# A change to a kernel

A Trainium2 kernel in Tile for eight cores. Each change is traced through the code before it is run; then its result is given, and at the end why.

## The inputs

From the reference program:

~~~python
D_MODEL = 2048
BATCH = 1
SEQ = 256
DEPTH = 2
GRID_W = 64
CTX_LEN = 256
N_MIXERS = 2
N_ATTN_LAYERS = (DEPTH + N_MIXERS - 1) // N_MIXERS
N_FOURIER_LAYERS = DEPTH // N_MIXERS
HEAD_DIM = 64
VALUE_DIM = 2 * HEAD_DIM
N_HEADS = D_MODEL // VALUE_DIM
Q_WIDTH = N_HEADS * 2 * HEAD_DIM
ATTN_WIDTH = N_HEADS * VALUE_DIM
ATTN_SCALE = HEAD_DIM ** -0.5
Q_BLOCK = 128
ROPE_THETA = 10000.0
ROPE_FREQS = HEAD_DIM // 4
FOURIER_GROUPS = 8
FOURIER_WIDTH = D_MODEL
FOURIER_GROUP_DIM = FOURIER_WIDTH // FOURIER_GROUPS
FFN_HIDDEN = ((8 * D_MODEL // 3 + 255) // 256) * 256
RMS_EPS = 1e-6
kernel_name = 'hybrid_diffattn_fnet_dit_trunk'
_drawn_inputs = setup_float32
def setup_float32(seed: int = 0) -> dict:
    key = jax.random.key(0)
    ks = jax.random.split(key, 16)
    nrm = jax.random.normal
    D = D_MODEL
    return {
        'x': nrm(ks[0], (BATCH, SEQ, D), jnp.float32),
        'c': nrm(ks[1], (BATCH, D), jnp.float32),
        'ctx': nrm(ks[2], (BATCH, CTX_LEN, D), jnp.float32),
        'c_ctx': nrm(ks[3], (D,), jnp.float32),
        'mod_w': nrm(ks[4], (DEPTH, D, 6 * D), jnp.float32) * (0.5 * D ** -0.5),
        'mod_b': 0.01 * nrm(ks[5], (DEPTH, 6 * D), jnp.float32),
        'norm_g': 1.0 + 0.05 * nrm(ks[6], (DEPTH, 4, D), jnp.float32),
        'ffn_w_gu': nrm(ks[7], (DEPTH, D, 2 * FFN_HIDDEN), jnp.float32) * D ** -0.5,
        'ffn_w_down': nrm(ks[8], (DEPTH, FFN_HIDDEN, D), jnp.float32) * FFN_HIDDEN ** -0.5,
        'attn_w_qkv': nrm(ks[9], (N_ATTN_LAYERS, D, 2 * Q_WIDTH + ATTN_WIDTH), jnp.float32) * D ** -0.5,
        'attn_w_o': nrm(ks[10], (N_ATTN_LAYERS, ATTN_WIDTH, D), jnp.float32) * ATTN_WIDTH ** -0.5,
        'attn_lambda': 0.1 * nrm(ks[11], (N_ATTN_LAYERS, 4, HEAD_DIM), jnp.float32),
        'attn_subln_g': 1.0 + 0.05 * nrm(ks[12], (N_ATTN_LAYERS, VALUE_DIM), jnp.float32),
        'four_w_in': nrm(ks[13], (N_FOURIER_LAYERS, D, FOURIER_WIDTH), jnp.float32) * D ** -0.5,
        'four_w_out': nrm(ks[14], (N_FOURIER_LAYERS, FOURIER_WIDTH, D), jnp.float32) * FOURIER_WIDTH ** -0.5,
    }
def setup_float32(seed=0):
    import zlib
    import numpy as np
    out = dict(_drawn_inputs(seed))
    spreads = {}
    factors = {}
    for name, (base, spread) in spreads.items():
        noise = np.random.default_rng([zlib.crc32(name.encode()), seed]).standard_normal(out[name].shape)
        drawn = base * np.exp(spread * noise) if base else spread * noise
        out[name] = __import__('jax').numpy.asarray(drawn.astype(out[name].dtype))
    for name, factor in factors.items():
        out[name] = (out[name] * factor).astype(out[name].dtype)
    return out
def setup_inputs():
    return {k: jnp.asarray(v).astype(jnp.bfloat16) for k, v in setup_float32(0).items()}
~~~

## The kernel

This version passes the check below. Parts that the changes do not touch are left out, as marked.

~~~python
import math
from contextlib import ExitStack
import numpy as np
import ml_dtypes
from concourse import mybir
import concourse.bass as bass
D = 2048
EPS = 1e-6
GROUPS = [list(range(8))]
def input_shard_spec():
    c = ("core_a", "core_b", "hbm")
    return {
        "norm_g": (None, None, c),
# ... lines 14 to 18 left out
def _tables():
    bf = ml_dtypes.bfloat16
# ... lines 21 to 27 left out
    rope = np.stack([np.cos(ang), np.sin(ang)], 1).astype(np.float32)
# ... lines 29 to 41 left out
    cs = np.concatenate([np.cos(th), np.sin(th), -np.sin(th)], 1) / 16
    dft = cs.reshape(2, 128, 768).transpose(1, 0, 2).copy().astype(bf)
    return consts, rope, dft, sel
def kernel(tc, ins, outs):
    nc = tc.nc
    bf = mybir.dt.bfloat16
# ... lines 48 to 50 left out
    AX = mybir.AxisListType
    ET = mybir.EngineType
    out = outs[0]
    SQD = math.sqrt(D)
# ... lines 55 to 57 left out
    rope_d = nc.inline_tensor(rope_np, name="k_rope")
    dft_d = nc.inline_tensor(dft_np, name="k_dft")
    sel_d = nc.inline_tensor(sel_np, name="k_sel")
    pid = nc.sync.partition_id()
    pida = nc.scalar.partition_id()
    def gate(inst, on):
        if on is not None:
            tc.add_manual_dep(
                inst.ins,
                on.ins.name,
                mybir.DependencyInfo(mybir.DependencyClass.Sync, mybir.DependencyReason.DATA),
                reason="order",
            )
    with ExitStack() as es:
        wp = es.enter_context(tc.sbuf_pool(name="w", bufs=7))
        cp = es.enter_context(tc.sbuf_pool(name="c", bufs=1))
        wk = es.enter_context(tc.sbuf_pool(name="wk", bufs=2))
        ap_ = es.enter_context(tc.sbuf_pool(name="act", bufs=1))
        pm = es.enter_context(tc.psum_pool(name="pm", bufs=8))
# ... lines 77 to 80 left out
        def load(t, src, on=None, eng=None):
            i = (eng or nc.sync).dma_start(out=t, in_=src)
            gate(i, on)
            if eng is None:
                if len(inflight) >= 4:
                    gate(i, inflight[-4])
                inflight.append(i)
            return i
        def dyn(src, c, s, lo, n):
            return src.rearrange("(k p) (s c) -> p k s c", p=128, c=c)[:, :, s, bass.ds(pid * (c // 8) + lo, n)]
        def load_k(w, src, on=None, parts=4):
            n = 16 // parts
            return [load(w[:, i * n : i * n + n], src[:, i * n : i * n + n], on) for i in range(parts)]
        def pe_tr(dst, src):
            nc.tensor.transpose(dst, src, ident)
        HB = [ap_.tile([128, 2, 8, 256], bf, name=f"hb{j}") for j in range(3)]
        hall = [HB[m // 2][:, m % 2] for m in range(6)]
        zbuf = ap_.tile([128, 2, 8, 256], bf, name="zbuf")
        sta = cp.tile([128, 4, 2, 8, 4], f32, name="sta")
# ... lines 100 to 102 left out
        cc = es.enter_context(tc.collective(
            replica_groups=GROUPS,
            shared_outs=[b[:] for b in HB] + [zbuf[:], sta[:], mm_[:], rmsall[:]], sems=50))
        nsent = [0]
        def send(dst, src, on=None):
            sem = cc.sems[nsent[0]]
            nsent[0] += 1
            inc = cc.remote_dma_broadcast_einops(dst, src, remote_sem=sem, repeat="R p f -> S p R f")
            gate(cc.last_trigger, on)
            cc.wait_inc(sem, inc, acquire=[dst])
        xin = wk.tile([128, 1024], bf, name="xin", tag="k2", bufs=4)
        dummy = cp.tile([1, 2], f32, name="dummy")
        nc.vector.memset(dummy[:], 0.0)
        nc.scalar.activation(dummy[:, 0:1], dummy[:, 1:2], ACT.Square)
        for w, nm, eng, pd in ((0, "x", None, pid), (1, "ctx", nc.scalar, pida)):
            for hf in range(2):
                load(xin[64 * hf + 32 * w : 64 * hf + 32 * w + 32, :],
                     ins[nm][0, bass.ds(pd * 32, 32), 1024 * hf : 1024 * hf + 1024], eng=eng)
        modw = {}
        def load_mod(i, s, on=None, parts=4):
            modw[i, s] = wtile()
            return load_k(modw[i, s], dyn(ins["mod_w"][i], 2048, s, 0, 256), on, parts)
        load_mod(0, 1)
        load_mod(0, 0)
        cst = cp.tile([128, 384], bf, name="cst")
        selt = cp.tile([128, 128], f32, name="selt")
        load(selt[:], sel_d[:, :], eng=nc.scalar)
        load(cst[:], consts_d[:, :], eng=nc.scalar)
# ... lines 131 to 139 stand in the diff
        ss = cp.tile([128, 2], f32, name="ss")
# ... lines 141 to 150 stand in the diff
        sse = cp.tile([128, 1], f32, name="sse")
        nc.vector.tensor_scalar(sse[:], ssp[:], D * EPS, None, ALU.add)
        r0 = cp.tile([128, 1], f32, name="r0")
        nc.gpsimd.tensor_tensor(r0[:], sse[:], mhalf[:, 0:1], ALU.pow)
        xs = wk.tile([128, 1024], bf, name="xs", tag="k2", bufs=4)
# ... lines 156 to 161 stand in the diff
        nc.scalar.activation(cth[:], vt_ps[:, 0:32], ACT.Tanh, scale=0.5)
        nc.vector.tensor_scalar(cth[:], cth[:], 0.5, 0.5, ALU.mult, ALU.add)
        cT = cp.tile([128, 32], bf, name="cT")
        nc.vector.tensor_tensor(cT[:], cth[:], vt_ps[:, 0:32], ALU.mult)
        vt = cp.tile([128, 41], f32, name="vt")
        nc.vector.tensor_copy(vt[:], vt_ps[:, 32:73])
        def g_own(i, n):
# ... lines 169 to 177 stand in the diff
        nc.scalar.activation(xpay[1][:], tpv[:, 1], ACT.Copy)
        def mod_thunks(i, s):
            ps = pm.tile([128, 2, 2], f32, name="mod_ps", tag="ps")
            w = modw[i, s]
            def mm(q, k):
                nc.tensor.matmul(ps[:, q, :], lhsT=w[:, k, 128 * q : 128 * q + 128], rhs=cT[:, k::16],
# ... lines 184 to 190 left out
        def mod_scale(dst, i, s, gi, j=0, ps=None):
            ps = ps if ps is not None else mod_mm(i, s)
            t = cp.tile([128, 2], f32, name=f"ms{i}{s}{j}")
            nc.vector.scalar_tensor_tensor(t[:], ps[:, :, j], 1.0, b_own(i, s), ALU.add, ALU.add)
            nc.vector.scalar_tensor_tensor(dst, t[:], SQD, g_own(i, gi), ALU.mult, ALU.mult)
            return ps
        def mod_shift(dst, i, s, ps=None):
            ps = ps if ps is not None else mod_mm(i, s)
            return ps, nc.vector.tensor_tensor(dst, ps[:, :, 0], b_own(i, s), ALU.add)
        def mod_gate(i, s, gi, ps=None):
# ... lines 201 to 203 left out
            nc.vector.tensor_tensor(t[:], ps[:, :, 0], b_own(i, s), ALU.add)
            nc.vector.scalar_tensor_tensor(a[:], t[:], SQD, g_own(i, gi), ALU.mult, ALU.mult)
            return a
        def weave(main, small, every=1, at=0):
            o, it = [], iter(small)
            for i, f in enumerate(main):
                o.append(f)
                if i >= at and (i - at) % every == 0:
                    g = next(it, None)
                    if g is not None:
                        o.append(g)
# ... lines 215 to 218 left out
        p_sh, _ = mod_shift(pay0[:, 2:4], 0, 0)
        last0 = nc.vector.tensor_tensor(pay0[:, 6:8], p_sh[:, :, 1], b_own(0, 0), ALU.add)
        wq, wk_, wv = wtile(), wtile(), wtile()
        qkv = ins["attn_w_qkv"][0]
        wqs = dyn(qkv, 2048, 0, 0, 256)
        load(wq[:, 0:4], wqs[:, 0:4], xready)
# ... lines 225 to 230 stand in the diff
        hTc = wtile()
        nc.gpsimd.memset(hTc[:, 0, 0:1], 0.0)
        send(xal, xpay[0][:].rearrange("p h j t -> p (h j t)"))
        send(m0, pay0[:])
        send(rmsall[:], rms0[:])
        send(xacv, xpay[1][:].rearrange("p h j t -> p (h j t)"), on=dk[0])
        load_k(wv, dyn(qkv, 2048, 2, 0, 256))
# ... lines 238 to 245 stand in the diff
            load_mod(0, s)
        wo = wtile()
        load_k(wo, ins["attn_w_o"][0].rearrange("(k p) n -> p k n", p=128))
        def load_gu(i, lo, n):
            gu = []
            for s in range(2):
                w = ap_.tile([128, 16, n], bf, name=f"gu{lo}", tag=f"gu{lo}", bufs=2)
                load_k(w, dyn(ins["ffn_w_gu"][i], 5632, s, lo, n), parts=8 if lo == 0 else 4)
                gu.append(w)
            return gu
        def load_dn(i):
            src = ins["ffn_w_down"][i].rearrange("(R h) n -> R h n", R=8)
            tiles = []
            for m in range(0, 6, 2):
                w = wtile()
                for j in range(2):
                    mm = m + j
                    n = 128 if mm < 5 else 64
                    for r0_ in (0, 4):
                        load(w[0:n, 8 * j + r0_ : 8 * j + r0_ + 4, :],
# ... lines 266 to 273 stand in the diff
        dft = ap_.tile([128, 2, 768], bf, name="dft")
        load(dft[:], dft_d[:, :, :])
        load_mod(1, 1)
        load_mod(1, 0)
        load_mod(1, 2)
        gu1 = [load_gu(1, 0, 384)]
        fout = wtile()
        load_k(fout, ins["four_w_out"][0].rearrange("(k p) n -> p k n", p=128))
        load_mod(1, 4)
        load_mod(1, 3)
        gu1.append(load_gu(1, 384, 320))
        load_mod(1, 5)
        dn1 = load_dn(1)
        hTl = ap_.tile([128, 16, 256], bf, name="hTl", tag="xT", bufs=2)
        def h_chunk(eng, dst, srcv, c, col):
            R, q = c // 2, c % 2
            src = srcv[:, :, 32 * c : 32 * c + 32]
            d = dst[:, c, :].rearrange("p (r t) -> p r t", r=8)
            sc, sh = m0[:, R, col + q : col + q + 1], m0[:, R, col + 2 + q : col + 3 + q]
            if eng == 0:
                nc.vector.tensor_scalar(d, src, sc, sh, ALU.mult, ALU.add)
# ... lines 295 to 298 left out
        qp = pm.tile([128, 2, 256], f32, name="qp", tag="ps")
        kp = pm.tile([128, 2, 256], f32, name="kp", tag="ps")
# ... lines 301 to 304 left out
        def rope_raw(ps, sc):
            raw = wk.tile([128, 2, 256], bf, name="raw", tag="k1", bufs=8)
            nc.scalar.activation(raw[:], ps[:], ACT.Copy, scale=sc)
            return raw
        def rope_apply(ps, raw, dst, sc):
            rp = pm.tile([128, 2, 256], f32, name="rp", tag="ps")
            nc.tensor.matmul(rp[:].rearrange("p a b -> p (a b)"), lhsT=rotm, rhs=raw[:].rearrange("p a b -> p (a b)"),
                             start=True, stop=True)
            t1 = wk.tile([128, 2, 256], f32, name="t1", tag="k2", bufs=4)
            t2 = wk.tile([128, 2, 256], f32, name="t2", tag="k2", bufs=4)
            nc.vector.scalar_tensor_tensor(t1[:], ps[:], sc, rope[:, 0:1, :].to_broadcast([128, 2, 256]), ALU.mult, ALU.mult)
            nc.vector.tensor_tensor(t2[:], rp[:], rope[:, 1:2, :].to_broadcast([128, 2, 256]), ALU.mult)
            nc.vector.tensor_tensor(dst, t1[:], t2[:], ALU.add)
        kT = ap_.tile([128, 2, 512], bf, name="kT")
        qT = ap_.tile([128, 2, 256], bf, name="qT", tag="qu")
# ... lines 320 to 324 left out
        rbp = pm.tile([128, 8, 32], f32, name="rbp", tag="ps")
        for R in range(8):
            nc.tensor.matmul(rbp[:, R, :], lhsT=rmsb[:, R : R + 1].to_broadcast([128, 128]), rhs=ident[:, 0:32],
# ... lines 328 to 330 left out
        xT = ap_.tile([128, 16, 256], bf, name="xT0", tag="xT", bufs=2)
        for c in range(16):
            nc.gpsimd.tensor_tensor(xT[:, c, :].rearrange("p (r t) -> p r t", r=8), xal[:, :, 32 * c : 32 * c + 32],
                                    rmst[:], ALU.mult)
# ... lines 335 to 343 left out
        nc.vector.tensor_tensor(lprod[:], lam4[:, :, 0, :], lam4[:, :, 1, :], ALU.mult)
        lsum = cp.tile([128, 2], f32, name="lsum")
        nc.vector.reduce_sum(lsum[:], lprod[:], AX.X)
# ... lines 347 to 350 left out
        sub08 = cp.tile([128, 1], f32, name="sub08")
        nc.vector.tensor_scalar(sub08[:], vt[:, 40:41], 0.8 * math.sqrt(128.0), None, ALU.mult)
        V = ap_.tile([128, 4, 256], bf, name="V")
        kcp = pm.tile([128, 2, 256], f32, name="kcp", tag="ps")
        for k in range(16):
            if k == 4:
                rope_apply(kp, rawk, kT[:, :, 0:256], 1.0)
# ... lines 358 to 363 stand in the diff
                for t in range(2):
                    nc.tensor.matmul(vp[:, t, :], lhsT=(hTl, hTc)[half][:, k, 128 * t : 128 * t + 128], rhs=wv[:, k, :],
                                     start=(k == 0 and t == 0), stop=(k == 15 and t == 1), skip_group_check=True)
        def at_scores(u):
            u["s"] = []
            for c in range(2):
                sp = pm.tile([128, 512], f32, name="sp", tag="ps")
                nc.tensor.matmul(sp[:], lhsT=qT[64 * c : 64 * c + 64, u["h"], 128 * u["t"] : 128 * u["t"] + 128],
                                 rhs=kT[64 * c : 64 * c + 64, u["h"], :], start=True, stop=True)
                u["s"].append(sp)
        def at_softmax(u):
            u["p"], u["d"], u["sm"] = [], [], wk.tile([128, 2], f32, name="sm")
            for c in range(2):
                mx = wk.tile([128, 1], f32, name=f"mx{c}")
                nc.vector.reduce_max(mx[:], u["s"][c][:], AX.X, negate=True)
                p = wk.tile([128, 512], bf, name=f"p{c}", tag="k1", bufs=8)
                nc.scalar.activation(p[:], u["s"][c][:], ACT.Exp, bias=mx[:], accum_out=u["sm"][:, c : c + 1])
                u["p"].append(p)
        def at_diag(u):
            rc = wk.tile([128, 2], f32, name="rc")
            nc.vector.reciprocal(rc[:], u["sm"][:])
            for c in range(2):
                d = wk.tile([128, 128], bf, name=f"dg{c}")
                nc.vector.tensor_scalar(d[:], ident, rc[:, c : c + 1], 1.0 if c == 0 else nlam[:], ALU.mult, ALU.mult)
                u["d"].append(d)
        def at_a(u):
            atp = pm.tile([128, 4, 128], f32, name="atp", tag="ps")
# ... lines 391 to 394 left out
            aT = wk.tile([128, 4, 128], bf, name="aT", tag="k1", bufs=8)
            nc.scalar.activation(aT[:], atp[:], ACT.Copy)
            u["aT"] = aT
        def at_o(us):
            op = pm.tile([128, 2, 128], f32, name="op", tag="ps")
            for u in us:
                for kt in range(4):
# ... lines 402 to 422 stand in the diff
        vp0 = pm.tile([128, 2, 256], f32, name="vp0", tag="ps")
        at_scores(U[0])
        at_softmax(U[0])
        v_mm(0, 0, 8, vp0)
        at_scores(U[1])
        at_diag(U[0])
        at_softmax(U[1])
        v_mm(0, 8, 16, vp0)
        nc.vector.tensor_copy(V[:, 0:2, :], vp0[:])
        vp1 = pm.tile([128, 2, 256], f32, name="vp1", tag="ps")
        at_a(U[0])
        at_scores(U[2])
        at_diag(U[1])
        at_softmax(U[2])
        v_mm(1, 0, 8, vp1)
        at_a(U[1])
        at_scores(U[3])
# ... lines 440 to 459 stand in the diff
        xb = wk.tile([128, 2, 256], bf, name="xb")
        nc.vector.tensor_copy(xb[:], tpo[:].rearrange("p q t j -> p q (t j)"))
        xx = wk.tile([128, 2, 256], bf, name="xx")
        nc.gpsimd.tensor_tensor(xx[:], xb[:], xb[:], ALU.mult)
        def run(mms, hooks=None):
            for i, f in enumerate(mms):
                if hooks and i in hooks:
                    hooks[i]()
                f()
            if hooks and len(mms) in hooks:
                hooks[len(mms)]()
        def proj(parts):
            yp = pm.tile([128, 2, 128], f32, name="yp", tag="ps")
            n = len(parts)
            def mm(idx, q):
                w, mv = parts[idx]
                nc.tensor.matmul(yp[:, q, :], lhsT=w[:, 128 * q : 128 * q + 128], rhs=mv,
                                 start=(idx == 0 and q == 0), stop=(idx == n - 1 and q == 1), skip_group_check=True)
            return yp, [lambda i=i, q=q: mm(i, q) for i in range(n) for q in range(2)]
        twos = cp.tile([128, 1], bf, name="twos")
        nc.vector.memset(twos[:], 2.0)
        class Passage:
            def __init__(self, idx, A, xb, xx, xT, mall):
                self.idx, self.A, self.xb, self.xx, self.xT, self.mall = idx, A, xb, xx, xT, mall
                self.x1 = ap_.tile([128, 16, 256], bf, name=f"x1_{idx}", tag="xT", bufs=2)
                self.hN = ap_.tile([128, 16, 258], bf, name=f"h_{idx}", tag="hN", bufs=1)
                self.xb1 = wk.tile([128, 2, 256], bf, name="xb")
# ... lines 487 to 492 stand in the diff
                d = self.h[T]
# ... lines 494 to 500 stand in the diff
                for j, (sq, v) in enumerate(parts):
                    for q in range(2):
                        nc.tensor.matmul(stp[:, j : j + 1], lhsT=sq[:, q, :], rhs=v, start=(q == 0), stop=(q == 1))
                stb = wk.tile([128, n], f32, name=nm)
                return stp, stb
            def s1(self, T):
                d = self.h[T]
                stp, stb = self.sums("st1", [(d["sq"], ones[:, 0:1])])
                nc.vector.tensor_scalar(stb[:], stp[:, 0:1], D * EPS / 8, None, ALU.add)
                send(sta[:, self.idx, T, :, 0:1], stb[:])
                send(zbuf[:, T], flat(d["z"][:]))
                d["zz"], d["xz"] = self.small("zz"), self.small("xz")
                nc.vector.tensor_tensor(d["zz"][:], d["z"][:], d["z"][:], ALU.mult)
                nc.vector.tensor_tensor(d["xz"][:], d["z"][:], self.xb[:, :, 128 * T : 128 * T + 128], ALU.mult)
            def s2(self, T):
                d = self.h[T]
                stp, stb = self.sums("st2", [(self.xx[:, :, 128 * T : 128 * T + 128], ones[:, 0:1]),
# ... lines 518 to 563 stand in the diff
                ts = slice(128 * T, 128 * T + 128)
                d = self.h[T]
                t = self.small("zr")
                nc.vector.tensor_tensor(t[:], d["z"][:], d["ryb"][:].to_broadcast([128, 2, 128]), ALU.mult)
                nc.vector.tensor_tensor(self.xb1[:, :, ts], self.xb[:, :, ts], t[:], ALU.add)
                nc.vector.tensor_tensor(self.xx1[:, :, ts], self.xb1[:, :, ts], self.xb1[:, :, ts], ALU.mult)
        MW = [128, 128, 128, 128, 128, 64]
        def gate_up(P, gu, hooks0, hooks1, extra, after):
            hN = P.hN
            def evac(m, ps):
                n = MW[m]
                bias = wk.tile([128, 3], f32, name="bias", tag="bias", bufs=4)
                for s in range(2):
                    nc.vector.tensor_copy(bias[0:n, s : s + 1], ps[s][0:n, 256:257])
                nc.vector.tensor_scalar(bias[0:n, 2:3], bias[0:n, 0:1], 0.5, None, ALU.mult)
                g, u = [wk.tile([128, 256], f32, name="gq", tag="k1", bufs=8) for _ in range(2)]
                nc.vector.tensor_tensor(g[0:n], ps[0][0:n, 0:256], P.r1b[0:n, 0, :], ALU.mult)
                sg = wk.tile([128, 256], bf, name="sg", tag="k1", bufs=8)
                nc.scalar.activation(sg[0:n, :], g[0:n, :], ACT.Tanh, scale=0.5, bias=bias[0:n, 2:3])
                nc.vector.tensor_tensor(u[0:n], ps[1][0:n, 0:256], P.r1b[0:n, 0, :], ALU.mult)
                hid = ap_.tile([128, 256], bf, name="hid", tag="hid", bufs=3)
                nc.vector.tensor_scalar(sg[0:n, :], sg[0:n, :], 0.5, 0.5, ALU.mult, ALU.add)
                a = wk.tile([128, 256], f32, name="ga", tag="k1", bufs=8)
                nc.vector.scalar_tensor_tensor(a[0:n, :], g[0:n, :], bias[0:n, 0:1], sg[0:n, :], ALU.add, ALU.mult)
                nc.vector.scalar_tensor_tensor(hid[0:n, :], u[0:n, :], bias[0:n, 1:2], a[0:n, :], ALU.add, ALU.mult)
                send(hall[m][0:n], hid[0:n, :])
            def mm(ps, m, k, s, t0, t1, first, last):
                n, off = MW[m], 128 * (m % 3)
                nc.tensor.matmul(ps[s][0:n, t0:t1], lhsT=gu[m // 3][s][:, k, off : off + n], rhs=hN[:, k, t0:t1],
                                 start=first, stop=last, skip_group_check=True)
            def banks():
                return [pm.tile([128, 257], f32, name="gp", tag="ps") for _ in range(2)]
            b3 = [banks() for _ in range(3)]
            run([lambda m=m, k=k, s=s: mm(b3[m], m, k, s, 0, 128, k == 0, False)
                 for k in range(16) for m in range(3) for s in range(2)], hooks0)
            n = 0
# ... lines 600 to 606 stand in the diff
                           for k in range(16) for s in range(2)], extra[m - 3]))
                evac(m, ps)
                after[m - 3]()
        def dn_parts(dn, T, ms=range(6)):
            return [(dn[m // 2][0 : MW[m], 8 * (m % 2) + R, :], hall[m][0 : MW[m], R, 128 * T : 128 * T + 128])
                    for m in ms for R in range(8)]
        nop = lambda: None
        def wo_parts(T):
            return [(wo[:, 2 * R + h, :], HB[0][:, T, R, 128 * h : 128 * h + 128]) for R in range(8) for h in range(2)]
        P1 = Passage(1, A1, xb, xx, xT, m1)
        y0, mms = proj(wo_parts(0))
# ... lines 618 to 642 stand in the diff
        y0, mm0 = proj(dn_parts(dn0, 0))
        y1, mm1 = proj(dn_parts(dn0, 1))
        scp, sct = mod_thunks(1, 1)
        shp, sht = mod_thunks(1, 0)
        run(weave(mm0[:64] + mm1[:32], sct + sht, at=24))
        mod_scale(pay2[:, 0:2], 1, 1, 0, ps=scp)
        mod_shift(pay2[:, 2:4], 1, 0, ps=shp)
        send(m2[:, :, 0:4], pay2[:])
        run(mm0[64:])
# ... lines 652 to 663 stand in the diff
        def fin_T(T, t0, t1):
            up = pm.tile([128, 2, t1 - t0], f32, name="up", tag="ps")
            for k in range(16):
                for q in range(2):
                    nc.tensor.matmul(up[:, q, :], lhsT=fin[:, k, 128 * q : 128 * q + 128], rhs=P2.hN[:, k, t0:t1],
                                     start=(k == 0 and q == 0), stop=(k == 15 and q == 1), skip_group_check=True)
            return up
        def fin_u(T, up):
            ts = slice(128 * T, 128 * T + 128)
            ur = wk.tile([128, 2, 128], f32, name="ur", tag="k1", bufs=8)
            nc.vector.tensor_tensor(ur[:], up[:, :, 0:128], P2.r1b[:, :, ts].to_broadcast([128, 2, 128]), ALU.mult)
            for q in range(2):
                nc.vector.tensor_scalar(uT[:, q, ts], ur[:, q, :], fbias[:, q : q + 1], None, ALU.add)
        def fin_v(T):
            ts = slice(128 * T, 128 * T + 128)
            vps = pm.tile([128, 512], f32, name="vps", tag="ps")
            for q in range(2):
                nc.tensor.matmul(vps[:], lhsT=uT[:, q, ts], rhs=dft[:, q, 0:512], start=(q == 0), stop=(q == 1))
            nc.scalar.activation(vb[:, T, 0:256], vps[:, 0:256], ACT.Copy)
# ... lines 683 to 693 stand in the diff
        fin_v(0)
        fin_v(1)
        fT = [ap_.tile([128, 2, 128], bf, name=f"fT{t}", tag=f"of{t}") for t in range(2)]
        for K in range(2):
            fp = pm.tile([128, 2, 128], f32, name="fp", tag="ps")
            n = 0
# ... lines 700 to 706 left out
            if K == 0:
                nc.scalar.activation(fT[K][:], fp[:], ACT.Copy)
# ... lines 709 to 711 left out
        P2.late(0)
        P2.late(1)
        pay3 = cp.tile([128, 4], f32, name="pay3")
        mod_scale(pay3[:, 0:2], 1, 4, 2)
        mod_shift(pay3[:, 2:4], 1, 3)
        send(m3[:, :, 0:4], pay3[:])
        def fo_parts(T):
            return [(fout[:, 2 * R + m, :], HB[0][:, T, R, 128 * m : 128 * m + 128]) for R in range(8) for m in range(2)]
        P3 = Passage(3, B1, P2.xb1, P2.xx1, P2.x1, m3)
        y0, mms = proj(fo_parts(0))
# ... lines 722 to 740 stand in the diff
        def nat(t):
            for c0 in (0, 8):
                tq = pm.tile([128, 8, 128], bf, name="tq", tag="ps")
# ... lines 744 to 750 stand in the diff
        nc.vector.tensor_copy(b2h[:, 0, :], B2[:])
        nc.vector.tensor_tensor(b2h[:, 1, :], B2[:], b2h[:, 0, :], ALU.subtract)
        gp = pm.tile([128, 256], f32, name="gbp", tag="ps")
        for q in range(2):
            for j in range(2):
                nc.tensor.matmul(gp[:, 128 * q : 128 * q + 128], lhsT=b2h[:, j, q : q + 1].to_broadcast([128, 128]),
                                 rhs=ident, start=(j == 0), stop=(j == 1))
        gb = wk.tile([128, 256], f32, name="gb", tag="k1", bufs=8)
        nc.vector.tensor_copy(gb[:], gp[:])
        yl = [pm.tile([128, 256], f32, name="yl", tag="ps") for _ in range(2)]
# ... lines 761 to 765 left out
        def last_y(T):
            sq = wk.tile([128, 256], bf, name="sql", tag="s5", bufs=12)
            ssl = wk.tile([128, 1], f32, name="ssl")
            nc.scalar.activation(sq[:], yl[T][:], ACT.Square, accum_out=ssl[:])
            zn = wk.tile([128, 256], bf, name="zn", tag="s5", bufs=12)
            nc.vector.tensor_tensor(zn[:], yl[T][:], gb[:], ALU.mult)
            send(sta[:, 0, T, :, 0:1], ssl[:])
            send(zbuf[:, T], zn[:])
        def last_out(T):
            S = wk.tile([128, 1], f32, name="Sf")
            nc.vector.reduce_sum(S[:], sta[:, 0, T, :, 0], AX.X)
            nc.vector.tensor_scalar(S[:], S[:], D * EPS, None, ALU.add)
            ry = wk.tile([128, 1], f32, name="ryf")
            nc.gpsimd.tensor_tensor(ry[:], S[:], mhalf[:, 0:1], ALU.pow)
            for hf in range(2):
                ob = wk.tile([128, 1024], bf, name="ob", tag="k2", bufs=4)
                zv = flat(zbuf[:, T, 4 * hf : 4 * hf + 4, :])
                xv = xnat[:, T, 1024 * hf : 1024 * hf + 1024]
                if hf == 0:
                    nc.vector.scalar_tensor_tensor(ob[:], zv, ry[:], xv, ALU.mult, ALU.add)
                else:
                    tm = wk.tile([128, 1024], bf, name="tm", tag="k2", bufs=4)
                    nc.scalar.activation(tm[:], zv, ACT.Copy, scale=ry[:])
                    nc.vector.tensor_tensor(ob[:], tm[:], xv, ALU.add)
# ... lines 790 to 798 left out
~~~

## The check

Each version is built for the chip and then run in the instruction-level simulator with its race detector on. The run must end, and the outputs must be finite and agree with the reference within bounds. A version can fail by a data race, a semaphore race, a deadlock, NaN or inf, wrong values, a read of memory that it has not written, or a refusal by the build. The simulator fills memory that was never written with NaN and refuses most reads of bytes that still belong to an earlier tile. Tile gives a tile its slot at its first write; tiles of one tag take their slots in the order in which the code first writes them, while other ready work may be reordered; a deadlock over slots is found when the kernel is built.

## Change 1, to the kernel above

~~~diff
--- before.py
+++ after.py
@@ -131,9 +131,14 @@
         ident, rotm, ones = cst[:, 0:128], cst[:, 128:256], cst[:, 256:384]
         vec = cp.tile([128, 128], bf, name="vec")
         nc.vector.memset(vec[:], 0.0)
-        load(vec[0:16, :], ins["c"][0].rearrange("(k p) -> k p", p=128), eng=nc.scalar)
-        load(vec[16:32, :], ins["c_ctx"].rearrange("(k p) -> k p", p=128), eng=nc.scalar)
-        load(vec[32:48, :], ins["norm_g"].rearrange("i n (q p) -> (i n q) p", p=128), eng=nc.scalar)
+        pidp = nc.gpsimd.partition_id()
+        load(vec[0:16, :], ins["c"][0].rearrange("(k p) -> k p", p=128), eng=nc.gpsimd)
+        load(vec[16:32, :], ins["c_ctx"].rearrange("(k p) -> k p", p=128), eng=nc.gpsimd)
+        load(vec[32:48, :], ins["norm_g"].rearrange("i n (q p) -> (i n q) p", p=128), eng=nc.gpsimd)
+        bsrc = ins["mod_b"].rearrange("i (s c) -> (i s) c", c=2048)
+        for q in range(2):
+            load(vec[48 + 12 * q : 60 + 12 * q, :], bsrc[:, bass.ds(pidp * 256 + q * 128, 128)], eng=nc.gpsimd)
+        load(vec[72:73, :], ins["attn_subln_g"][:, :], eng=nc.gpsimd)
         mhalf = cp.tile([128, 2], f32, name="mhalf")
         nc.vector.memset(mhalf[:], -0.5)
         junk = wk.tile([128, 1024], bf, name="junk", tag="k2", bufs=4)
@@ -141,10 +146,6 @@
         nc.scalar.activation(junk[:, 0:512], xin[:, 0:512], ACT.Square, accum_out=ss[:, 0:1])
         nc.vector.scalar_tensor_tensor(junk[:, 512:1024], xin[:, 512:1024], 1.0, xin[:, 512:1024], ALU.mult, ALU.mult,
                                        accum_out=ss[:, 1:2])
-        bsrc = ins["mod_b"].rearrange("i (s c) -> (i s) c", c=2048)
-        for q in range(2):
-            load(vec[48 + 12 * q : 60 + 12 * q, :], bsrc[:, bass.ds(pida * 256 + q * 128, 128)], eng=nc.scalar)
-        load(vec[72:73, :], ins["attn_subln_g"][:, :], eng=nc.scalar)
         ssp = pm.tile([128, 1], f32, name="ssp", tag="ps")
         for j in range(2):
             nc.tensor.matmul(ssp[:], lhsT=selt[:], rhs=ss[:, j : j + 1], start=(j == 0), stop=(j == 1))
@@ -156,6 +157,9 @@
         nc.vector.tensor_scalar(xs[:], xin[:], r0[:], None, ALU.mult)
         rms0 = cp.tile([128, 1], f32, name="rms0")
         nc.vector.tensor_tensor(rms0[:], sse[:], r0[:], ALU.mult)
+        tp = pm.tile([128, 8, 128], bf, name="tp", tag="ps")
+        for j in range(8):
+            pe_tr(tp[:, j, :], xs[:, 128 * j : 128 * j + 128])
         vt_ps = pm.tile([128, 128], bf, name="vt_ps", tag="ps")
         pe_tr(vt_ps[:], vec[:])
         cth = cp.tile([128, 32], f32, name="cth")
@@ -169,9 +173,6 @@
             return vt[:, (i * 4 + n) * 2 : (i * 4 + n) * 2 + 2]
         def b_own(i, s):
             return vt[:, 16 + i * 6 + s : 16 + i * 6 + s + 13 : 12]
-        tp = pm.tile([128, 8, 128], bf, name="tp", tag="ps")
-        for j in range(8):
-            pe_tr(tp[:, j, :], xs[:, 128 * j : 128 * j + 128])
         xpay = [wk.tile([128, 2, 8, 32], bf, name=f"xpay{w}", tag="k1", bufs=8) for w in range(2)]
         tpv = tp[:].rearrange("p j (h w t) -> p w h j t", h=2, w=2)
         xready = nc.vector.tensor_copy(xpay[0][:], tpv[:, 0])
@@ -225,6 +226,8 @@
         load(wq[:, 4:8], wqs[:, 4:8])
         load(wq[:, 8:12], wqs[:, 8:12], last0)
         load(wq[:, 12:16], wqs[:, 12:16])
+        rope = ap_.tile([128, 2, 256], f32, name="rope", tag="rv")
+        load(rope[:], rope_d[:, :, :])
         dk = load_k(wk_, dyn(qkv, 2048, 1, 0, 256))
         xal = HB[1][:].rearrange("p a r f -> p (a r f)").rearrange("p (r f) -> p r f", r=8)
         xacv = HB[2][:].rearrange("p a r f -> p (a r f)").rearrange("p (r f) -> p r f", r=8)
@@ -238,8 +241,6 @@
         xown = ap_.tile([128, 2, 256], bf, name="xown")
         for t in range(2):
             load(xown[:, t, :], ins["x"][0, 128 * t : 128 * t + 128, bass.ds(pid * 256, 256)])
-        rope = ap_.tile([128, 2, 256], f32, name="rope", tag="rv")
-        load(rope[:], rope_d[:, :, :])
         lamt = cp.tile([128, 256], bf, name="lamt")
         load(lamt[:], ins["attn_lambda"].rearrange("a b c -> (a b c)").partition_broadcast(128))
         for s in (4, 3, 2):
@@ -266,8 +267,9 @@
                              src[r0_ : r0_ + 4, 128 * mm : 128 * mm + n, :].rearrange("R p n -> p R n"))
                 tiles.append(w)
             return tiles
-        gu0 = [load_gu(0, 0, 384), load_gu(0, 384, 320)]
+        gu0 = [load_gu(0, 0, 384)]
         load_mod(0, 5)
+        gu0.append(load_gu(0, 384, 320))
         dn0 = load_dn(0)
         fin = wtile()
         load_k(fin, ins["four_w_in"][0].rearrange("(k p) n -> p k n", p=128))
@@ -358,6 +360,7 @@
             head_mm(kcp, wk_, hTc, k)
         nc.scalar.activation(kT[:, :, 256:512], kcp[:], ACT.Copy)
         oT = [ap_.tile([128, 2, 128], bf, name=f"oT{t}", tag=f"of{t}") for t in range(2)]
+        oready = []
         U = [dict(h=h, t=t) for t in range(2) for h in range(2)]
         def v_mm(half, k0, k1, vp):
             for k in range(k0, k1):
@@ -402,21 +405,21 @@
                     nc.tensor.matmul(op[:, u["h"], :], lhsT=u["aT"][:, kt, :],
                                      rhs=V[:, kt, 128 * u["h"] : 128 * u["h"] + 128], start=(kt == 0), stop=(kt == 3))
             oss = wk.tile([128, 2], f32, name="oss")
-            for h in range(2):
-                oj = wk.tile([128, 128], bf, name="oj")
-                nc.scalar.activation(oj[:], op[:, h, :], ACT.Square, accum_out=oss[:, h : h + 1])
+            oj = wk.tile([128, 2, 128], bf, name="oj", tag="s5", bufs=12)
+            nc.scalar.activation(oj[:, 0, :], op[:, 0, :], ACT.Square, accum_out=oss[:, 0:1])
+            nc.scalar.activation(oj[:, 1, :], op[:, 1, :], ACT.Square, accum_out=oss[:, 1:2])
             ose = wk.tile([128, 2], f32, name="ose")
             nc.vector.tensor_scalar(ose[:], oss[:], 128 * EPS, None, ALU.add)
             orr = wk.tile([128, 2], f32, name="orr")
             nc.gpsimd.tensor_tensor(orr[:], ose[:], mhalf[:], ALU.pow)
             return op, orr
         def at_n(T, op, orr):
-            on = wk.tile([128, 2, 128], bf, name="on")
+            on = wk.tile([128, 2, 128], bf, name="on", tag="s5", bufs=12)
             otp = pm.tile([128, 2, 128], bf, name="otp", tag="ps")
             for h in range(2):
                 nc.vector.tensor_scalar(on[:, h, :], op[:, h, :], orr[:, h : h + 1], None, ALU.mult)
                 pe_tr(otp[:, h, :], on[:, h, :])
-            nc.vector.tensor_scalar(oT[T][:], otp[:], sub08[:], None, ALU.mult)
+            oready.append(nc.vector.tensor_scalar(oT[T][:], otp[:], sub08[:], None, ALU.mult))
             send(HB[0][:, T], flat(oT[T][:]))
         def flat(t):
             return t.rearrange("p a b -> p (a b)")
@@ -440,20 +443,21 @@
         at_diag(U[2])
         at_softmax(U[3])
         v_mm(1, 8, 16, vp1)
-        nc.vector.tensor_copy(V[:, 2:4, :], vp1[:])
+        nc.scalar.activation(V[:, 2, :], vp1[:, 0, :], ACT.Copy)
+        nc.vector.tensor_copy(V[:, 3, :], vp1[:, 1, :])
         tpo = pm.tile([128, 2, 2, 128], bf, name="tpo", tag="ps")
         for q in range(2):
             for t in range(2):
                 pe_tr(tpo[:, q, t, :], xown[:, t, 128 * q : 128 * q + 128])
+        o0 = at_o(U[0:2])
         at_diag(U[3])
-        o0 = at_o(U[0:2])
         at_a(U[2])
         at_a(U[3])
+        o1 = at_o(U[2:4])
         at_n(0, *o0)
-        o1 = at_o(U[2:4])
+        at_n(1, *o1)
         pay1 = cp.tile([128, 4], f32, name="pay1")
         mod_scale(pay1[:, 0:2], 0, 4, 2)
-        at_n(1, *o1)
         mod_shift(pay1[:, 2:4], 0, 3)
         send(m1[:, :, 0:4], pay1[:])
         A1 = mod_gate(0, 2, 1)
@@ -487,6 +491,8 @@
                 self.xx1 = wk.tile([128, 2, 256], bf, name="xx")
                 self.h = [dict(), dict()]
                 self.r1b = wk.tile([128, 1, 256], bf, name="r1b")
+                self.sy = wk.tile([128, 2], f32, name="sy")
+                self.ry = wk.tile([128, 2], bf, name="ry")
             def small(self, nm):
                 return wk.tile([128, 2, 128], bf, name=nm, tag="s5", bufs=12)
             def a(self, T, yp):
@@ -494,7 +500,7 @@
                 d["z"], d["sq"] = self.small("z"), self.small("sq")
                 nc.scalar.activation(d["sq"][:], yp[:], ACT.Square)
                 for q in range(2):
-                    nc.vector.tensor_scalar(d["z"][:, q, :], yp[:, q, :], self.A[:, q : q + 1], None, ALU.mult)
+                    self.zi = nc.vector.tensor_scalar(d["z"][:, q, :], yp[:, q, :], self.A[:, q : q + 1], None, ALU.mult)
             def sums(self, nm, parts):
                 n = len(parts)
                 stp = pm.tile([128, 3], f32, name="stp", tag="ps")
@@ -518,46 +524,56 @@
                                              (d["zz"], ones[:, 0:1]), (d["xz"], twos[:])])
                 nc.vector.tensor_copy(stb[:], stp[:])
                 send(sta[:, self.idx, T, :, 1:4], stb[:])
-            def spread(self, r, dst):
+            def b1a(self, T):
+                d = self.h[T]
+                nc.vector.reduce_sum(self.sy[:, T : T + 1], sta[:, self.idx, T, :, 0], AX.X)
+                nc.gpsimd.tensor_tensor(self.ry[:, T : T + 1], self.sy[:, T : T + 1], mhalf[:, 0:1], ALU.pow)
+            def b1b(self, T):
+                d = self.h[T]
+                d["ryb"] = wk.tile([128, 1, 128], bf, name="ryb")
                 bp = pm.tile([128, 128], f32, name="bp", tag="ps")
-                nc.tensor.matmul(bp[:], lhsT=r[:, 0:1].to_broadcast([128, 128]), rhs=ident, start=True, stop=True)
-                nc.vector.tensor_copy(dst, bp[:])
-            def b1(self, T):
-                d = self.h[T]
-                d["sy"] = wk.tile([128, 1], f32, name="sy")
-                nc.vector.reduce_sum(d["sy"][:], sta[:, self.idx, T, :, 0], AX.X)
-                d["ry"] = wk.tile([128, 1], bf, name="ry")
-                nc.gpsimd.tensor_tensor(d["ry"][:], d["sy"][:], mhalf[:, 0:1], ALU.pow)
-                d["ryb"] = wk.tile([128, 1, 128], bf, name="ryb")
-                self.spread(d["ry"], d["ryb"][:, 0, :])
-            def b2(self, T):
-                d = self.h[T]
-                S = wk.tile([128, 3], f32, name="S")
-                nc.vector.reduce_sum(S[:], sta[:, self.idx, T, :, 1:4].rearrange("p r s -> p s r"), AX.X)
-                qy = wk.tile([128, 1], f32, name="qy")
-                nc.vector.reciprocal(qy[:], d["sy"][:])
-                nc.vector.scalar_tensor_tensor(qy[:], S[:, 1:2], qy[:], S[:, 0:1], ALU.mult, ALU.add)
-                e = wk.tile([128, 1], f32, name="e")
-                nc.vector.scalar_tensor_tensor(e[:], d["ry"][:], S[:, 2:3], qy[:], ALU.mult, ALU.add)
-                nc.vector.tensor_scalar(e[:], e[:], D * EPS, None, ALU.add)
-                r1 = wk.tile([128, 1], bf, name="r1")
-                nc.gpsimd.tensor_tensor(r1[:], e[:], mhalf[:, 0:1], ALU.pow)
-                self.spread(r1, self.r1b[:, 0, 128 * T : 128 * T + 128])
-            def c(self, T, gs):
+                nc.tensor.matmul(bp[:], lhsT=self.ry[:, T : T + 1].to_broadcast([128, 128]), rhs=ident, start=True, stop=True)
+                nc.vector.tensor_copy(d["ryb"][:, 0, :], bp[:])
+            def b2a(self):
+                S = wk.tile([128, 2, 3], f32, name="S")
+                nc.vector.reduce_sum(S[:], sta[:, self.idx, :, :, 1:4].rearrange("p t r s -> p t s r"), AX.X)
+                qy = wk.tile([128, 2], f32, name="qy")
+                nc.vector.reciprocal(qy[:], self.sy[:])
+                nc.vector.tensor_tensor(qy[:], S[:, :, 1], qy[:], ALU.mult)
+                nc.vector.scalar_tensor_tensor(qy[:], S[:, :, 0], D * EPS, qy[:], ALU.add, ALU.add)
+                e = wk.tile([128, 2], f32, name="e")
+                nc.vector.tensor_tensor(e[:], self.ry[:], S[:, :, 2], ALU.mult)
+                nc.vector.tensor_tensor(e[:], e[:], qy[:], ALU.add)
+                self.r1 = wk.tile([128, 2], bf, name="r1")
+                nc.gpsimd.tensor_tensor(self.r1[:], e[:], mhalf[:], ALU.pow)
+            def b2b(self):
+                bp = pm.tile([128, 256], f32, name="bp", tag="ps")
+                for T in range(2):
+                    nc.tensor.matmul(bp[:, 128 * T : 128 * T + 128], lhsT=self.r1[:, T : T + 1].to_broadcast([128, 128]),
+                                     rhs=ident, start=True, stop=True)
+                nc.vector.tensor_copy(self.r1b[:, 0, :], bp[:])
+            def c(self, T):
                 ts = slice(128 * T, 128 * T + 128)
                 zv = zbuf[:, T].rearrange("p r (q t) -> p (r q) t", q=2)
-                for g in gs:
+                t = {}
+                def mul(g):
+                    t[g] = wk.tile([128, 4, 128], bf, name="tt", tag="k1", bufs=8)
+                    nc.vector.tensor_tensor(t[g][:], zv[:, 4 * g : 4 * g + 4, :],
+                                            self.h[T]["ryb"][:].to_broadcast([128, 4, 128]), ALU.mult)
+                def add(g):
                     cs = slice(4 * g, 4 * g + 4)
-                    t = wk.tile([128, 4, 128], bf, name="tt", tag="k1", bufs=8)
-                    nc.vector.tensor_tensor(t[:], zv[:, cs, :], self.h[T]["ryb"][:].to_broadcast([128, 4, 128]), ALU.mult)
-                    nc.vector.tensor_tensor(self.x1[:, cs, ts], self.xT[:, cs, ts], t[:], ALU.add)
+                    nc.vector.tensor_tensor(self.x1[:, cs, ts], self.xT[:, cs, ts], t[g][:], ALU.add)
+                def gain(g):
                     for j in range(4):
                         c, q = 4 * g + j, j % 2
                         sc = self.mall[:, c // 2, q : q + 1]
-                        if j % 2 == 0:
+                        if j == 0 or (j == 2 and g % 2 == 0):
                             nc.vector.tensor_scalar(self.hN[:, c, ts], self.x1[:, c, ts], sc, None, ALU.mult)
                         else:
                             nc.scalar.activation(self.hN[:, c, ts], self.x1[:, c, ts], ACT.Copy, scale=sc)
+                order = [(mul, 0), (mul, 1), (add, 0), (mul, 2), (add, 1), (gain, 0), (mul, 3), (add, 2), (gain, 1),
+                         (add, 3), (gain, 2), (gain, 3)]
+                return [lambda f=f, g=g: f(g) for f, g in order]
             def shift_vec(self):
                 nc.vector.tensor_copy(self.hN[:, :, 256].rearrange("p (r q) -> p r q", q=2), self.mall[:, :, 2:4])
             def late(self, T):
@@ -600,7 +616,9 @@
             for m in range(3):
                 run([lambda k=k, s=s: mm(b3[m], m, k, s, 128, 257, False, k == 15)
                      for k in range(16) for s in range(2)], hooks1[m])
-                evac(m, b3[m])
+                if m > 0:
+                    evac(m - 1, b3[m - 1])
+            evac(2, b3[2])
             for m in range(3, 6):
                 ps = banks()
                 run(weave([lambda k=k, s=s: mm(ps, m, k, s, 0, 257, k == 0, k == 15)
@@ -618,25 +636,27 @@
         run(mms)
         P1.a(0, y0)
         y1, mms = proj(wo_parts(1))
-        run(mms, {12: lambda: P1.s1(0), 28: lambda: P1.s2(0)})
+        run(mms, {10: lambda: P1.s1(0), 28: lambda: P1.s2(0)})
         P1.a(1, y1)
+        P1.s1(1)
+        P1.b1a(0)
+        P1.b1b(0)
         P1.shift_vec()
-        P1.s1(1)
-        P1.s2(1)
-        P1.b1(0)
-        P1.c(0, range(4))
+        c0 = P1.c(0)
+        run(c0[:8])
+        P1.b1a(1)
+        run(c0[8:])
         def h1a():
-            P1.b1(1)
-            P1.c(1, range(4))
+            P1.b1b(1)
+            run(P1.c(1))
+            P1.b2a()
         def h1b():
             P1.late(0)
             P1.late(1)
-            P1.b2(0)
-            P1.b2(1)
         pay2 = cp.tile([128, 4], f32, name="pay2")
         A2p, A2t = mod_thunks(0, 5)
         A2 = []
-        gate_up(P1, gu0, {48: h1a}, [{31: h1b}, None, None], [[], A2t, []],
+        gate_up(P1, gu0, {14: lambda: P1.s2(1), 44: h1a}, [None, {31: P1.b2b}, {31: h1b}], [[], A2t, []],
                 [nop, lambda: A2.append(mod_gate(0, 5, 3, A2p)), nop])
         A2 = A2[0]
         P2 = Passage(2, A2, P1.xb1, P1.xx1, P1.x1, m2)
@@ -652,12 +672,13 @@
         P2.a(0, y0)
         B1p, B1t = mod_thunks(1, 2)
         run(weave(mm1[32:], B1t, at=20),
-            {14: lambda: P2.s1(0), 36: lambda: (P2.s2(0), P2.shift_vec()), 92: lambda: P2.b1(0)})
-        P2.c(0, range(2))
+            {11: lambda: P2.s1(0), 28: lambda: (P2.s2(0), P2.shift_vec(), P2.b1a(0)), 92: lambda: P2.b1b(0)})
+        c0 = P2.c(0)
+        run(c0[:4])
         P2.a(1, y1)
-        P2.c(0, range(2, 4))
+        P2.s1(1)
+        run(c0[4:])
         B1 = mod_gate(1, 2, 1, B1p)
-        P2.s1(1)
         uT = ap_.tile([128, 2, 256], bf, name="uT", tag="qu")
         vb = ap_.tile([128, 2, 512], bf, name="vb", tag="rv")
         fbias = cp.tile([128, 2], f32, name="fbias")
@@ -683,11 +704,14 @@
             nc.vector.tensor_copy(vb[:, T, 256:512], vps[:, 256:512])
         up0 = fin_T(0, 0, 128)
         P2.s2(1)
-        P2.b2(0)
-        P2.b1(1)
-        P2.c(1, range(4))
-        P2.b2(1)
+        P2.b1a(1)
+        P2.b1b(1)
+        c1 = P2.c(1)
+        run(c1[:6])
+        P2.b2a()
+        run(c1[6:])
         up1 = fin_T(1, 128, 257)
+        P2.b2b()
         nc.vector.tensor_copy(fbias[:], up1[:, :, 128])
         fin_u(0, up0)
         fin_u(1, up1)
@@ -722,19 +746,20 @@
         run(mms)
         P3.a(0, y0)
         y1, mms = proj(fo_parts(1))
-        run(mms, {12: lambda: P3.s1(0), 28: lambda: P3.s2(0)})
+        run(mms, {10: lambda: P3.s1(0), 28: lambda: P3.s2(0)})
         P3.a(1, y1)
+        P3.s1(1)
+        P3.b1a(0)
+        P3.b1b(0)
         P3.shift_vec()
-        P3.s1(1)
-        P3.s2(1)
-        P3.b1(0)
-        P3.c(0, range(4))
+        c0 = P3.c(0)
+        run(c0[:8])
+        P3.b1a(1)
+        run(c0[8:])
         def h3a():
-            P3.b1(1)
-            P3.c(1, range(4))
-        def h3b():
-            P3.b2(0)
-            P3.b2(1)
+            P3.b1b(1)
+            run(P3.c(1))
+            P3.b2a()
         B2p, B2t = mod_thunks(1, 5)
         B2 = []
         xnat = wtile()[:].rearrange("p a b -> p (a b)").rearrange("p (t n) -> p t n", t=2)
@@ -744,7 +769,7 @@
                 for c in range(8):
                     pe_tr(tq[:, c, :], P3.x1[:, c0 + c, 128 * t : 128 * t + 128])
                 nc.vector.tensor_copy(xnat[:, t, 128 * c0 : 128 * c0 + 1024], flat(tq[:]))
-        gate_up(P3, gu1, {48: h3a}, [{31: h3b}, None, None], [[], B2t, []],
+        gate_up(P3, gu1, {14: lambda: P3.s2(1), 44: h3a}, [None, {31: P3.b2b}, None], [[], B2t, []],
                 [lambda: nat(0), lambda: (nat(1), B2.append(mod_gate(1, 5, 3, B2p))), nop])
         B2 = B2[0]
         b2h = cp.tile([128, 2, 2], bf, name="b2h")
~~~

### Trace

1. Hunks in order.
   - `vec` loads move to the gpsimd queue, with a new `pidp`; `mod_b` and `attn_subln_g` loads move up.
   - `tp` transposes go ahead of `vt_ps` (PSUM tag "ps").
   - `rope` (tag "rv") loads before `dk`.
   - `gu0`'s second half loads after `load_mod(0, 5)`.
   - `oready` is new; `oj` and `on` move to tag "s5".
   - The evacuation of `vp1` splits between ScalarE and VectorE.
   - `at_o`, `at_diag`, `at_n` are reordered.
   - `sy`, `ry` become [128,2] tiles per Passage; `b1`, `b2`, `spread` become `b1a`, `b1b`, `b2a`, `b2b`.
   - `c` returns thunks.
   - `gate_up` evacuates one m late.
   - Call sites of P1, P2, P3 move.

2. `vec` loads. `nc.vector.memset(vec[:], 0.0)` still precedes all six DMAs, so Tile orders each behind it. Rows are 0:16, 16:32, 32:48, 48:60, 60:72, 72:73: disjoint and the same as before. `pidp` comes from the gpsimd engine that issues the dynamic slice. These are plain bf16-to-bf16 copies, legal from GpSimd. `bsrc` is defined before its loop, and `pida` now serves `ctx` alone. The reader `pe_tr(vt_ps[:], vec[:])` comes after every write.

3. `tp` moved up. Its source `xs` is written just before, and `ident` is a slice of `cst`, loaded earlier. Banks live are `ssp` (already read), `tp`, `vt_ps`: far below eight.

4. `rope` moved. Does its slot collide with `vb`, same tag? `vb` is first written in `fin_v`, long after the last `rope_apply`. `rope` has no earlier holder, so its DMA cannot stall the sync queue on a slot.

5. Weight order, wp with bufs=7, by printed wtile calls: mod(0,1), mod(0,0), wq, wk_, wv, hTc, mod(0,4) fill seven; mod(0,3), mod(0,2), wo are 8 to 10; mod(0,5) is 11 and needs four releases. The first two mods, wq, wk_, wv and hTc all finish by the V matmuls, none of which needs gu0's second half. That half is now behind mod(0,5) and is first read at m=3 of `gate_up`. mod(0,5) is read by `A2t` at m=4, after its load. dn0 follows both, as before. No cycle.

6. Attention. `at_o(U[0:2])` needs aT of U0 and U1 (both `at_a` done) and V 0 to 3; V[:,2] and V[:,3] are written just above. ScalarE and VectorE both read the bank of `vp1`: could they collide? The Trainium skill's PSUM page says two reading engines on one bank and quadrant do raise an error, but Tile serializes same-bank accesses of two engines within a tensor, and both reads are on the one tile `vp1`. Closed.

7. The order is then `at_diag(U[3])`, `at_a(U[2])`, `at_a(U[3])`, `at_o(U[2:4])`, so dg of U3 exists before its use. dg0 and dg1 have two slots each; U3 takes U1's, freed by `at_a(U[1])`. PSUM: tpo, op0, atp, atp, op1, otp, otp: at most seven even with no release, and the sp and vp1 tiles release on ops already issued. `orr`, `oss`, `ose` have two slots for two calls.

8. Tag s5, twelve slots: oj0, oj1, on0, on1, then P1's z, sq, zz, xz for T=0 and T=1, making twelve. `zr` in `late(0)` is the thirteenth; oj0 is dead since `at_o`. z of P1 lives until `late`, which precedes every P2 tile. All are [128,2,128] bf16 or as large. No hold-up.

9. Statistics. `sy[:, T]` and `ry[:, T]` are written by `b1a(T)`; `b2a` reads both columns. P1: b1a(0), then b1a(1) after `c0[:8]`, then `h1a` at hook 44 runs b1b(1), c(1), b2a. `sta` columns 1:4 come from s2(0) at 28 of the projection and s2(1) at hook 14 of gate_up, both before 44. P2: b1a(0) at 28, b1b(0) at 92, s2(1), b1a(1), b1b(1), then `c1[:6]`, b2a. P3 copies P1. No unwritten column is read.

10. Algebra of `b2a`: S0 + D*EPS + S1/sy + ry*S2, the old e term for term. The reduce input is [128,2,3,8] over the last axis, out [128,2,3]. `pow` uses `mhalf` [128,2], which matches. GpSimd operands are all SBUF. VectorE pairs start at partition 0.

11. `b2b`: two matmuls with start=True into columns 0:128 and 128:256 of one bank. Does the second start destroy the first? It clears bits, not data, and the first group is finished, so the copy reads right values.

12. `c` order: mul0, mul1, add0, mul2, add1, gain0, mul3, add2, gain1, add3, gain2, gain3. Each add(g) follows mul(g), each gain follows its add. Lambdas bind f and g as defaults. At most two `tt` tiles are live in tag k1, eight slots. gain covers j 0 to 3 either way: for odd g, j=0 on VectorE and 1, 2, 3 on ScalarE. ryb is read at call time, after b1b(T) everywhere. Split P2: `c0[:4]`, a(1), s1(1), `c0[4:]`, then `fin_T(0, 0, 128)`: all sixteen chunks of hN are written.

13. `gate_up`. b3 is six banks, first written at i=0 to 5. At 14 stp is the seventh; at 44 b1b's bp takes another. Columns 128:257 are read only after this run, hence after c(1) and `shift_vec`. m=0: no evac. m=1: hook 31 runs b2b with six banks held plus one bp: fits. Then evac(0), which reads `r1b`, already written. m=2: evac(1), then evac(2). m=3 takes two free banks, and the evacs need nothing later. Hook keys 31 fall inside runs of 32. Slot deadlock is excluded.

14. Cross-core reuse. evac(0) sends hid into hall[0], which held oT of T=0 on peers. Is a peer still reading it? evac(0) needs hN columns 128:257, hence c(1), hence every peer's zbuf[:,1], which that peer sends after its y1 and y0 projections. Closed. zbuf rewritten by P2: needs hall from all peers, sent after their c(0) and c(1) fed the matmuls. P2 to P3: fT depends on up0 and up1, thus on both c halves. `P2.s1(1)` now precedes `c0[4:]` but writes zbuf[:,1], while c0 reads zbuf[:,0]. P1's zbuf[:,1] was consumed everywhere by then. sta slices are per idx, T and column; last_y's idx 0 is untouched by the passages.

15. HB[1] holds `xal`, read by GpSimd for xT; hall[2] overwrites it. The sender's evac(2) needs r1b, so every peer's s2 sums, which read `xx`, written by GpSimd after the xT products in code order. evac(0) needed the old r1b through the same sums, so that chain keeps its links. Lines 335 to 343 are left out and unchanged.

16. Waits around remote statistics. b1b(0) makes TensorE wait for sta of T=0, sent by peers in s1(0), before their own wait. b1a(1) waits for T=1 values, sent in s1(1) ahead of b1a(0). b2a waits for s2(1), sent at hook 14, needing only local data. No circle among cores; send count is unchanged, one fresh semaphore each.

17. `late` moves to m=2's hook: reads z, ryb, xb, all live. P2's first ryb write comes later. r1b, sy, ry have two slots: P3 takes P1's, long dead. `oready` and `zi` are stored and unread in the printed lines. SBUF shrinks by the old oj and on tags.

18. Weighing: no fault was met. The riskiest new access is evac(0)'s read of `P.r1b`, now written as late as m=1; `{31: P1.b2b}` before `evac(m - 1, b3[m - 1])` closes it. Remaining doubt lies in cross-core order and the gpsimd queue. The forecast is a pass.

Verdict before the run: it passes the check (chance of passing: 86 in 100).

### Result

The version passed the check.

## Why change 1 passed

A near version failed with a data race:

~~~text
concourse.bass_interp.WorkerRaceCondition: Worker process crashed during simulation: 1 (exit code 1), 2 (exit code 1), 3 (exit code 1), 4 (exit code 1), 5 (exit code 1), 6 (exit code 1), 7 (exit code 1), 8 (exit code 1)
Worker 1 raised bass_rust.RaceCondition: Multi-core race on sta_119: prior op issued by core 2, current op issued by core 2 (detected on core 0)
WRITE(sta_119) without proper synchronization with prior op WRITE(sta_119) that updates collective_23_88 to 14, but this WRITE only waited on collective_23_88 >= 0.
[cut]
~~~

From that version to this one:

~~~diff
--- before.py
+++ after.py
@@ -680,5 +680,4 @@
         run(c0[4:])
         B1 = mod_gate(1, 2, 1, B1p)
-        P2.s1(1)
         uT = ap_.tile([128, 2, 256], bf, name="uT", tag="qu")
         vb = ap_.tile([128, 2, 512], bf, name="vb", tag="rv")
~~~

The near version breaks at the move of `P2.s1(1)`. This change adds the call ahead of `run(c0[4:])` and deletes the one after `B1 = mod_gate(1, 2, 1, B1p)`. Inside it, `send(sta[:, self.idx, T, :, 0:1], stb[:])` broadcasts into slice idx 2, T=1, column 0 on every core. With one call, each core sends into that slice once.

The near version differs by one line: it still held the old call as well. Both calls then send into the same bytes, on different semaphores because `send` takes a fresh `cc.sems[nsent[0]]`. `cc.wait_inc` executes nothing by default and orders this core's later accesses of the acquired buffer, so by itself it does not order a second remote write behind the first on a peer. The message fits: two WRITEs to `sta`, both issued by core 2 and detected on core 0, the later having waited only for `collective_23_88 >= 0` while the earlier raises it to 14. The message names no call; the one-line difference does.

That rule comes from the message and the settled meaning of `wait_inc`. The early call is also safe against its neighbour: it rewrites `zbuf[:, 1]`, while the remaining `c0` thunks read `zbuf[:, 0]`.

On a chip. No chip run of this version is shown, and a pass in the simulator leaves that open.

The trace in hindsight. The forecast was right. Steps 14 and 16 carry it together: sta slices are separate "per idx, T and column", and the "send count is unchanged". Neither says outright that the second `P2.s1(1)` must go, and the last step ranked r1b as the riskiest access instead.

Step 16 is false for P2: "sent in s1(1) ahead of b1a(0)". There `P2.b1a(0)` runs in hook 28, before `P2.s1(1)`; also "sent at hook 14" holds for P1 and P3 only, since `P2.s2(1)` follows `fin_T(0, 0, 128)`. No circle arises, because b1a(0) needs only the T=0 sums sent at hook 11.

Step 9's P2 hook at 92 rests on the left-out thunk count. The pass settles, for the simulator, the doubts over cross-core order and the gpsimd queue.

To carry over. When a call that broadcasts into a fixed slice of a shared buffer is moved, check that the old call is gone, because the sender's `cc.wait_inc` alone does not order a second remote write to the same bytes of a peer; such a rewrite needs an order by way of the peers between the two, for example a chain of data from them, as the `zbuf` rewrites from one passage to the next have.
